# A change to a kernel

A Trainium2 kernel in Tile. Each change is traced through the code before it is run; then its result is given, and at the end why.

## The reference

~~~python
import math
import jax, jax.numpy as jnp
from jax import lax
import numpy as np
D_MODEL = 1024
BATCH = 1
SEQ = 4096
DEPTH = 1
MIX_WIDTH = D_MODEL
CONV_WIDTH = MIX_WIDTH // 2
ATTN_HEADS = 8
HEAD_DIM = (MIX_WIDTH - CONV_WIDTH) // ATTN_HEADS
ATTN_WIDTH = ATTN_HEADS * HEAD_DIM
CONV_K = 3
DILATED_CONFIGS = ((128, 1), (512, 4), (2048, 16))
Q_BLOCK = 128
NUM_BUCKETS = 32
MAX_DISTANCE = 1024
EPS = 1e-6
NEG = -1e30
kernel_name = "hybrid_shortconv_dilated_attn_block"
def rmsnorm(x, w):
    xf = x.astype(jnp.float32)
    y = xf * lax.rsqrt(jnp.mean(xf * xf, axis=-1, keepdims=True) + EPS)
    return (y * w.astype(jnp.float32)).astype(x.dtype)
def t5_bucket(rel):
    half_b = NUM_BUCKETS // 2
    max_exact = half_b // 2
    ret = jnp.where(rel > 0, half_b, 0)
    n = jnp.abs(rel)
    nf = jnp.maximum(n, 1).astype(jnp.float32)
    large = max_exact + (jnp.log(nf / max_exact) / math.log(MAX_DISTANCE / max_exact)
                         * (half_b - max_exact)).astype(jnp.int32)
    large = jnp.minimum(large, half_b - 1)
    return ret + jnp.where(n < max_exact, n, large)
def dilated_window_attention(q, k, v, rel_bias, window, dilation):
    b, s, nh, dh = q.shape
    half = window // (2 * dilation)
    length = s // dilation
    n_blk = -(-length // Q_BLOCK)
    padded = n_blk * Q_BLOCK
    kb_len = Q_BLOCK + 2 * half
    bd = b * dilation
    def to_residue(t):
        t = t.reshape(b, length, dilation, nh, dh)
        return t.transpose(0, 2, 3, 1, 4).reshape(bd, nh, length, dh)
    qr = jnp.pad(to_residue(q), ((0, 0), (0, 0), (0, padded - length), (0, 0)))
    qr = qr.reshape(bd, nh, n_blk, Q_BLOCK, dh)
    pad_kv = ((0, 0), (0, 0), (half, padded - length + half), (0, 0))
    kr = jnp.pad(to_residue(k), pad_kv)
    vr = jnp.pad(to_residue(v), pad_kv)
    key_idx = jnp.arange(n_blk)[:, None] * Q_BLOCK + jnp.arange(kb_len)[None, :]
    kblk = kr[:, :, key_idx]
    vblk = vr[:, :, key_idx]
    logits = jnp.einsum('bhnqd,bhnkd->bhnqk', qr, kblk,
                        preferred_element_type=jnp.float32) * (dh ** -0.5)
    rel = jnp.arange(kb_len)[None, :] - half - jnp.arange(Q_BLOCK)[:, None]
    band = jnp.abs(rel) <= half
    buckets = t5_bucket(jnp.clip(rel, -half, half) * dilation)
    bias = rel_bias[buckets].astype(jnp.float32).transpose(2, 0, 1)
    key_pos = key_idx - half
    key_ok = (key_pos >= 0) & (key_pos < length)
    mask = band[None, :, :] & key_ok[:, None, :]
    logits = jnp.where(mask[None, None], logits + bias[None, :, None], NEG)
    m = jnp.max(logits, axis=-1, keepdims=True)
    p = jnp.exp(logits - m)
    denom = jnp.sum(p, axis=-1, keepdims=True)
    o = jnp.einsum('bhnqk,bhnkd->bhnqd', p, vblk.astype(jnp.float32)) / denom
    lse = (m + jnp.log(denom))[..., 0]
    o = o.reshape(bd, nh, padded, dh)[:, :, :length]
    o = o.reshape(b, dilation, nh, length, dh).transpose(0, 3, 1, 2, 4).reshape(b, s, nh, dh)
    lse = lse.reshape(bd, nh, padded)[:, :, :length]
    lse = lse.reshape(b, dilation, nh, length).transpose(0, 3, 1, 2).reshape(b, s, nh)
    return o, lse
def short_gated_conv(u, gate_b, gate_c, conv_w, conv_b):
    pad = (CONV_K - 1) // 2
    z = lax.conv_general_dilated(gate_c * u, conv_w[:, None, :].astype(u.dtype),
                                 window_strides=(1,), padding=((pad, pad),),
                                 dimension_numbers=('NWC', 'WIO', 'NWC'),
                                 feature_group_count=CONV_WIDTH)
    return gate_b * (z + conv_b.astype(u.dtype))
def setup_inputs(seed: int = 0) -> dict:
    key = jax.random.key(seed)
    ks = jax.random.split(key, 9)
    proj_cols = 4 * CONV_WIDTH + 4 * ATTN_WIDTH
    x = jax.random.normal(ks[0], (BATCH, SEQ, D_MODEL), jnp.float32)
    norm_w = 1.0 + 0.05 * jax.random.normal(ks[1], (D_MODEL,), jnp.float32)
    w_in = jax.random.normal(ks[2], (D_MODEL, proj_cols), jnp.float32) * D_MODEL ** -0.5
    conv_w = jax.random.normal(ks[3], (CONV_K, CONV_WIDTH), jnp.float32) * CONV_K ** -0.5
    conv_b = 0.01 * jax.random.normal(ks[4], (CONV_WIDTH,), jnp.float32)
    q_norm_w = 1.0 + 0.05 * jax.random.normal(ks[5], (HEAD_DIM,), jnp.float32)
    k_norm_w = 1.0 + 0.05 * jax.random.normal(ks[6], (HEAD_DIM,), jnp.float32)
    rel_bias = 0.5 * jax.random.normal(ks[7], (NUM_BUCKETS, ATTN_HEADS), jnp.float32)
    w_out = jax.random.normal(ks[8], (MIX_WIDTH, D_MODEL), jnp.float32) * MIX_WIDTH ** -0.5
    return {"x": x, "norm_w": norm_w, "w_in": w_in, "conv_w": conv_w, "conv_b": conv_b,
            "q_norm_w": q_norm_w, "k_norm_w": k_norm_w, "rel_bias": rel_bias, "w_out": w_out}
def reference(x, norm_w, w_in, conv_w, conv_b, q_norm_w, k_norm_w, rel_bias, w_out):
    b, s, _ = x.shape
    for _layer in range(DEPTH):
        h = rmsnorm(x, norm_w)
        proj = jnp.einsum('bsd,de->bse', h, w_in)
        c, a = CONV_WIDTH, ATTN_WIDTH
        splits = [c, 2 * c, 3 * c, 4 * c, 4 * c + a, 4 * c + 2 * a, 4 * c + 3 * a]
        u, g_b, g_c, z_conv, q, k, v, z_attn = jnp.split(proj, splits, axis=-1)
        y_conv = short_gated_conv(u, g_b, g_c, conv_w, conv_b) * jax.nn.silu(z_conv)
        q = rmsnorm(q.reshape(b, s, ATTN_HEADS, HEAD_DIM), q_norm_w)
        k = rmsnorm(k.reshape(b, s, ATTN_HEADS, HEAD_DIM), k_norm_w)
        v = v.reshape(b, s, ATTN_HEADS, HEAD_DIM)
        outs, lses = [], []
        for window, dilation in DILATED_CONFIGS:
            o_i, lse_i = dilated_window_attention(q, k, v, rel_bias, window, dilation)
            outs.append(o_i)
            lses.append(lse_i)
        mix = jax.nn.softmax(jnp.stack(lses, axis=0), axis=0)
        o = jnp.einsum('gbsh,gbshd->bshd', mix, jnp.stack(outs, axis=0))
        y_attn = o.reshape(b, s, ATTN_WIDTH).astype(x.dtype) * jax.nn.silu(z_attn)
        y = jnp.concatenate([y_conv, y_attn], axis=-1)
        x = x + jnp.einsum('bse,ed->bsd', y, w_out)
    return x
_drawn_inputs = setup_inputs
def setup_inputs(seed=0):
    import zlib
    import numpy as np
    out = dict(_drawn_inputs(seed))
    spreads = {}
    factors = {'conv_b': 8.0, 'q_norm_w': 8.0, 'k_norm_w': 8.0, 'rel_bias': 3.227}
    for name, (base, spread) in spreads.items():
        noise = np.random.default_rng([zlib.crc32(name.encode()), seed]).standard_normal(out[name].shape)
        drawn = base * np.exp(spread * noise) if base else spread * noise
        out[name] = __import__('jax').numpy.asarray(drawn.astype(out[name].dtype))
    for name, factor in factors.items():
        out[name] = (out[name] * factor).astype(out[name].dtype)
    return out
~~~

## The kernel

This version passes the check below. Parts that the changes do not touch are left out, as marked.

~~~python
import math
from contextlib import ExitStack
import concourse.bass as bass
import concourse.tile as tile
from concourse import mybir
from concourse._compat import with_exitstack
import concourse._compat as _compat
def _warn_once_fixed(msg, *args, **kwargs):
    kwargs.pop("level", None)
_compat.warn_once_per_call_stack = _warn_once_fixed
_compat.log.warn_once_per_call_stack = _warn_once_fixed
F32 = mybir.dt.float32
F32R = mybir.dt.float32r
F16 = mybir.dt.float16
I32 = mybir.dt.int32
AF = mybir.ActivationFunctionType
OP = mybir.AluOpType
AX = mybir.AxisListType
PSUM = bass.MemoryType.PSUM
DRAM = bass.MemoryType.DRAM
S = 4096
D = 1024
WC = 4 * D
H = 8
DH = 64
KT = D // 128
NT = S // 128
DILS = (1, 4, 16)
HALF = 64
NBK = 32
EPS = 1e-6
RW = 2 * (DH + 2)
P_SCALE = 16384.0
V_SCALE = 1024.0
QK_SCALE = 1024.0
BIG = 3.0e38
VEC = 383
def dap(t, off, dims):
    return bass.AP(tensor=t.tensor, offset=t.offset + off, ap=[list(d) for d in dims])
@with_exitstack
def tile_hybrid_block(
# ... lines 42 to 47 left out
    conv_b: bass.AP,
    q_norm_w: bass.AP,
    k_norm_w: bass.AP,
    rel_bias: bass.AP,
    w_out: bass.AP,
    onehot: bass.AP,
    out: bass.AP,
):
# ... lines 56 to 59 left out
    dram = ctx.enter_context(tc.tile_pool(name="dram", bufs=1, space=DRAM))
    hT_d = [dram.tile([128, KT, 256], F32, name=f"hT{c}") for c in range(16)]
    qs_d = dram.tile([H, 128, S], F16, name="qs_d")
    ks_d = dram.tile([H, 128, S], F16, name="ks_d")
    v_d = dram.tile([S, H, 128], F16, name="v_d")
    sz_d = dram.tile([S, 512], F32, name="sz_d")
    y_d = dram.tile([4, 128, S], F32, name="y_d")
    o_d = [dram.tile([S, 4, RW], F32, name=f"o_d{g}") for g in range(3)]
    vec_d = dram.tile([H, 3, VEC], F32, name="vec_d")
    bv_d = dram.tile([H, 3, 128, VEC], F32, name="bv_d")
    consts = ctx.enter_context(tc.tile_pool(name="consts", bufs=1))
    wpool = ctx.enter_context(tc.tile_pool(name="wpool", bufs=1))
    stage = [None]
    def bank(n, shape, dt=F32):
        return ps.tile(shape, dt, name=f"bank{n % 8}")
    identf = consts.tile([128, 128], F32, name="identf")
    ident16 = consts.tile([128, 128], F16, name="ident16")
    alpha = consts.tile([128, 1], F32, name="alpha")
    cvec = consts.tile([128, DH], F32, name="cvec")
    cw = consts.tile([128, 4, 4], F32, name="cw")
    wh = [wpool.tile([128, 512], F32R, name=f"wh{i}") for i in range(16)]
    wl = [wpool.tile([128, 512], F32R, name=f"wl{i}") for i in range(16)]
    hbh = [wpool.tile([128, KT, 256], F32R, name=f"hbh{i}") for i in range(2)]
    hbl = [wpool.tile([128, KT, 256], F32R, name=f"hbl{i}") for i in range(2)]
    def split(hi, lo, src, hi_eng, lo_eng):
        if len(hi.shape) == 3 and len(src.shape) == 2:
            src = src.rearrange("p (a b) -> p a b", a=hi.shape[1])
        if hi_eng is nc.scalar:
            nc.scalar.activation(hi, src, AF.Copy)
        else:
            hi_eng.tensor_copy(hi, src)
        lo_eng.tensor_tensor(lo, src, hi.bitcast(F32), op=OP.subtract)
    def stage_in(src):
        st = stage[0].tile([128, 512], F32, name="wst")
        nc.sync.dma_start(st if len(src.ap) == 2 else st.rearrange("p (a b) -> p a b", a=src.ap[1][1]), src)
        return st
    def w_tasks(pieces, ahead=3):
        got = {}
        def dma(n):
            got[n] = stage_in(pieces[n][2])
        def spl(n):
            hi, lo, _, he, le = pieces[n]
            split(hi, lo, got.pop(n), he, le)
        tasks = [lambda n=n: dma(n) for n in range(ahead)]
        for n in range(len(pieces)):
            tasks.append(lambda n=n: spl(n))
            if n + ahead < len(pieces):
                tasks.append(lambda n=n: dma(n + ahead))
        return tasks
    def spaced(tasks, first, gap):
        out = tasks[:4] + [lambda: None] * first
        for n, task in enumerate(tasks[4:]):
            out.append(task)
            if n % 2 or n > 7:
                out += [lambda: None] * gap
        return out
    def run_tasks(tasks, n=None):
        for _ in range(len(tasks) if n is None else min(n, len(tasks))):
            tasks.pop(0)()
    def conv_w_pieces(sweep, g):
        pieces = []
        for kt in range(KT):
            src = dap(w_in, kt * 128 * WC + (2 * sweep + g) * 128, [[WC, 128], [512, 4], [1, 128]])
            pieces.append((wh[g * 8 + kt], wl[g * 8 + kt], src,
                           *((nc.scalar, nc.gpsimd if kt % 2 else nc.vector) if sweep == 0 else (nc.scalar if kt % 2 else nc.vector, nc.gpsimd))))
        return pieces
    def w_out_pieces(g):
        pieces = []
        for i in range(8 * g, 8 * g + 8):
            kt, j = i // 2, i % 2
            src = w_out[kt * 128:(kt + 1) * 128, j * 512:(j + 1) * 512]
            pieces.append((wh[i], wl[i], src, nc.scalar, nc.gpsimd if i % 2 else nc.vector))
        return pieces
    phA = ExitStack()
    stage[0] = phA.enter_context(tc.tile_pool(name="stageA", bufs=4))
    pa = phA.enter_context(tc.tile_pool(name="pa", bufs=1))
    ps = ctx.enter_context(tc.tile_pool(name="ps", bufs=1, space=PSUM))
    wh2 = [pa.tile([128, 512], F32R, name=f"wh2_{i}") for i in range(16)]
    wl2 = [pa.tile([128, 512], F32R, name=f"wl2_{i}") for i in range(16)]
    vinv = pa.tile([128, 512], F32, name="vinv")
    mhalf = pa.tile([128, H], F32, name="mhalf")
    nc.vector.memset(mhalf, -0.5)
    XT = {}
    def load_x(t):
        XT[t] = pa.tile([128, D], F32, name="xt", bufs=2)
        nc.sync.dma_start(XT[t], xf[t * 128:(t + 1) * 128, :])
    load_x(0)
    nwc = pa.tile([128, KT], F32, name="nwc")
    nc.sync.dma_start(nwc, dap(norm_w, 0, [[1, 128], [128, KT]]))
    cq = pa.tile([128, 3, DH], F32, name="cq")
    nc.sync.dma_start(cq[:, 0, :], dap(q_norm_w, 0, [[0, 128], [1, DH]]))
    nc.sync.dma_start(cq[:, 1, :], dap(k_norm_w, 0, [[0, 128], [1, DH]]))
    jp = pa.tile([128, 128], I32, name="wk", bufs=3)
    nc.gpsimd.iota(jp, pattern=[[1, 128]], base=0, channel_multiplier=-1)
    nc.vector.tensor_scalar(identf, jp, 0.0, None, op0=OP.is_equal)
    nc.vector.tensor_copy(ident16, identf)
    ones = pa.tile([128, 128], F32R, name="ones")
    nc.vector.tensor_scalar(ones, jp, 0.0, 1.0, op0=OP.mult, op1=OP.add)
    def w_in_piece(cg, kt):
        return w_in[kt * 128:(kt + 1) * 128, cg * 512:(cg + 1) * 512]
    def w_in_tasks(cg, hi, lo):
        return w_tasks([(hi[kt], lo[kt], w_in_piece(cg, kt), nc.scalar, nc.vector) for kt in range(KT)])
    def rsqrt1(ss, n, scale, tag):
        ms = pa.tile([128, n], F32, name="rs_m" + tag, bufs=4)
        r0 = pa.tile([128, n], F32, name="rs_r" + tag, bufs=4)
        nc.vector.tensor_scalar(ms, ss, scale, EPS, op0=OP.mult, op1=OP.add)
        nc.gpsimd.tensor_tensor(r0, ms, mhalf[:, :n], op=OP.pow)
        return ms, r0
    def rsqrt2(rs, mul):
        ms, r0 = rs
        tt = pa.tile(ms.shape, F32, name=f"rs_t{ms.shape[1]}", bufs=2)
        nc.vector.tensor_tensor(tt, r0, r0, op=OP.mult)
        nc.vector.tensor_tensor(tt, tt, ms, op=OP.mult)
        nc.vector.tensor_scalar(tt, tt, -0.5 * mul, 1.5 * mul, op0=OP.mult, op1=OP.add)
        nc.vector.tensor_tensor(r0, r0, tt, op=OP.mult)
        return r0
    HT = {}
    RX = {}
    def stats1(t):
        sq = pa.tile([128, D], F16, name="xsq")
        ss = pa.tile([128, 1], F32, name="ssx", bufs=2)
        nc.scalar.activation(sq, XT[t], AF.Square, accum_out=ss)
        RX[t] = rsqrt1(ss, 1, 1.0 / D, "x")
    def stats2(t):
        nc.vector.tensor_scalar(XT[t], XT[t], rsqrt2(RX.pop(t), 1.0), None, op0=OP.mult)
    def x_transpose(t):
        half = slice((t % 2) * 128, (t % 2) * 128 + 128)
        hi, lo = hbh[(t // 2) % 2][:, :, half], hbl[(t // 2) % 2][:, :, half]
        for g in range(2):
            p = bank(4 + g, [128, 4, 128])
            h32 = pa.tile([128, 4, 128], F32, name="h32", bufs=3)
            for k in range(4):
                kt = 4 * g + k
                nc.tensor.transpose(p[:, k, :], XT[t][:, kt * 128:(kt + 1) * 128], identf)
            s = slice(4 * g, 4 * g + 4)
            nc.vector.tensor_tensor(h32, p, nwc[:, s, None].to_broadcast([128, 4, 128]), op=OP.mult)
            nc.scalar.activation(hi[:, s], h32, AF.Copy)
            nc.gpsimd.tensor_tensor(lo[:, s], h32, hi[:, s].bitcast(F32), op=OP.subtract)
            nc.sync.dma_start(hT_d[t // 2][:, s, half], h32)
        HT[t] = (hi, lo)
    def mm(ts, j, hi_w, lo_w, between=None):
        out = [bank(j + n, [128, 512]) for n in range(len(ts))]
        for kt in range(KT):
            for p, t in zip(out, ts):
                hi, lo = HT[t]
                nc.tensor.matmul(p, hi[:, kt, :], hi_w[kt], start=kt == 0, stop=False)
                nc.tensor.matmul(p, hi[:, kt, :], lo_w[kt], start=False, stop=False)
                nc.tensor.matmul(p, lo[:, kt, :], hi_w[kt], start=False, stop=kt == KT - 1)
            for task in (between or {}).get(kt, ()):
                task()
        return out
    Q16 = {}
    PQ = {}
    def post_qk1(t, which, p):
        sq = pa.tile([128, 512], F32, name="wk", bufs=3)
        nc.scalar.activation(sq, p, AF.Square)
        ss = pa.tile([128, H], F32, name="ssq", bufs=2)
        nc.vector.tensor_reduce(ss, sq.rearrange("p (h d) -> p h d", h=H), axis=AX.X, op=OP.add)
        PQ[t, which] = (p, rsqrt1(ss, H, 1.0 / DH, "q"))
    def post_qk2(t, which, buf=None):
        p, rs = PQ.pop((t, which))
        r = rsqrt2(rs, 1.0 if which == "q" else QK_SCALE)
        qn = pa.tile([128, H, DH], F32, name="wk", bufs=3)
        nc.vector.tensor_tensor(qn, p.rearrange("p (h d) -> p h d", h=H),
                                r[:, :, None].to_broadcast([128, H, DH]), op=OP.mult)
        if which == "q":
            nc.vector.tensor_tensor(qn, qn, cvec[:, None, :].to_broadcast([128, H, DH]), op=OP.mult)
        q16 = pa.tile([128, H, 128], F16, name="h16" + (buf or which))
        nc.scalar.activation(q16[:, :, 0:DH], qn, AF.Copy)
        nc.vector.tensor_tensor(q16[:, :, DH:128], qn, q16[:, :, 0:DH], op=OP.subtract)
        Q16[t, which] = q16
    def stacks(t, which):
        p = bank(6 + (which == "k"), [128, H, 128], F16)
        q16 = Q16.pop((t, which))
        for h in range(H):
            nc.tensor.transpose(p[:, h, :], q16[:, h, :], ident16)
        e = pa.tile([128, H, 128], F16, name="ste", bufs=2)
        nc.scalar.activation(e, p, AF.Copy)
        dst = qs_d if which == "q" else ks_d
        nc.sync.dma_start(dap(dst, t * 128, [[S, 128], [128 * S, H], [1, 128]]), e)
    def post_v(t, p):
        v16 = pa.tile([128, H, 128], F16, name="h16v")
        v32 = pa.tile([128, 512], F32, name="wk", bufs=3)
        nc.vector.tensor_tensor(v32, p, vs, op=OP.mult)
        pv = v32.rearrange("p (h d) -> p h d", h=H)
        nc.scalar.activation(v16[:, :, 0:DH], pv, AF.Copy)
        nc.vector.tensor_tensor(v16[:, :, DH:128], pv, v16[:, :, 0:DH], op=OP.subtract)
        nc.sync.dma_start(v_d[t * 128:(t + 1) * 128], v16)
    def post_z(t, p):
        sz = pa.tile([128, 512], F32, name="wk", bufs=3)
        nc.scalar.activation(sz, p, AF.Tanh, scale=0.5)
        nc.vector.scalar_tensor_tensor(sz, sz, 1.0, p, op0=OP.add, op1=OP.mult)
        nc.gpsimd.tensor_tensor(sz, sz, vinv, op=OP.mult)
        nc.sync.dma_start(sz_d[t * 128:(t + 1) * 128], sz)
    vs = pa.tile([128, 512], F32, name="vs")
    def w_v_tasks():
        got = {}
        def dma(n):
            got[n] = stage_in(w_in_piece(6, n))
        def spl(n):
            st = got.pop(n)
            nc.scalar.activation(wl2[8 + n], st, AF.Abs, scale=nwc[:, n:n + 1])
            split(wh2[n], wl2[n], st, nc.scalar, nc.vector)
        def fin():
            pcs = bank(7, [128, 512])
            for n in range(KT):
                nc.tensor.matmul(pcs, ones, wl2[8 + n], start=n == 0, stop=n == KT - 1)
            nc.vector.tensor_scalar(vinv, pcs, 1e-30, None, op0=OP.max)
            nc.vector.reciprocal(vs, vinv)
            nc.vector.tensor_scalar(vs, vs, V_SCALE, None, op0=OP.mult)
            nc.vector.tensor_scalar(vinv, vinv, 0.5 / (V_SCALE * P_SCALE), None, op0=OP.mult)
        tasks = [lambda n=n: dma(n) for n in range(3)]
        for n in range(KT):
            tasks.append(lambda n=n: spl(n))
            if n + 3 < KT:
                tasks.append(lambda n=n: dma(n + 3))
        return tasks + [fin]
    rb = pa.tile([NBK + 1, H], F32, name="rb")
    ria = pa.tile([128, 1], F32, name="ria")
    OH = {}
    def bias_load(g):
        if g == 0:
            nc.vector.memset(rb, 1.0)
            nc.sync.dma_start(rb[0:NBK, :], rel_bias)
        OH[g] = pa.tile([128, 512], F32, name="wk", bufs=3)
        nc.sync.dma_start(OH[g][0:NBK + 1, 0:VEC], onehot[:, g, :])
    def bias_rows(g):
        if g == 0:
            nc.vector.reciprocal(ria, alpha)
        oh = OH.pop(g)
        bv = pa.tile([128, 512], F32, name="wk", bufs=3)
        p = bank(4, [128, 512])
        nc.tensor.matmul(p[0:H, 0:VEC], rb, oh[0:NBK + 1, 0:VEC], start=True, stop=True)
        nc.vector.tensor_scalar(bv[0:H, 0:VEC], p[0:H, 0:VEC], ria[0:H, :], BIG, op0=OP.mult, op1=OP.min)
        nc.sync.dma_start(vec_d[:, g, :], bv[0:H, 0:VEC])
    def bias_copies(g):
        nc.sync.dma_start(dap(bv_d, g * 128 * VEC, [[3 * 128 * VEC, H], [VEC, 128], [1, VEC]]),
                          dap(vec_d, g * VEC, [[3 * VEC, H], [0, 128], [1, VEC]]))
    def first_chunk_pieces():
        pieces = []
        for g in range(4):
            s = slice(2 * g, 2 * g + 2)
            pieces.append((hbh[0][:, s], hbl[0][:, s], hT_d[0][:, s], nc.scalar, nc.vector))
        return pieces
    def taps():
        for j in range(3):
            nc.sync.dma_start(cw[:, :, j], dap(conv_w, j * 512, [[1, 128], [128, 4]]))
        nc.sync.dma_start(cw[:, :, 3], dap(conv_b, 0, [[1, 128], [128, 4]]))
    def gains():
        nc.vector.scalar_tensor_tensor(cq[:, 2, :], cq[:, 0, :], -0.125, cq[:, 1, :], op0=OP.mult, op1=OP.mult)
        cab = pa.tile([128, DH], F32, name="cab")
        nc.vector.scalar_tensor_tensor(cab, cq[:, 2, :], -1.0, cq[:, 2, :], op0=OP.mult, op1=OP.max)
        cm = pa.tile([128, 2], F32, name="cm")
        nc.vector.tensor_reduce(cm[:, 0:1], cab, axis=AX.X, op=OP.max)
        nc.vector.tensor_scalar(cm[:, 0:1], cm[:, 0:1], 1e-30, None, op0=OP.max)
        nc.vector.tensor_scalar(alpha, cm[:, 0:1], 1.0 / (QK_SCALE * QK_SCALE), None, op0=OP.mult)
        nc.vector.reciprocal(cm[:, 1:2], cm[:, 0:1])
        nc.vector.tensor_scalar(cvec, cq[:, 2, :], cm[:, 1:2], QK_SCALE, op0=OP.mult, op1=OP.mult)
    WQ, WK, WV, WZ = (wh[0:8], wl[0:8]), (wh[8:16], wl[8:16]), (wh2[0:8], wl2[0:8]), (wh2[8:16], wl2[8:16])
    load_x(1)
    tq = w_in_tasks(4, *WQ)
    run_tasks(tq, 3)
    stats1(0)
    stats1(1)
    stats2(0)
    x_transpose(0)
    stats2(1)
    x_transpose(1)
    run_tasks(tq)
    pq = mm((0, 1), 0, *WQ)
    run_tasks(w_in_tasks(5, *WK))
    pk = mm((0, 1), 2, *WK)
    load_x(2)
    load_x(3)
    tv = w_v_tasks()
    run_tasks(tv, 5)
    post_qk1(0, "q", pq[0])
    post_qk1(1, "q", pq[1])
    gains()
    run_tasks(tv, 4)
    post_qk2(0, "q")
    run_tasks(tv, len(tv) - 1)
    pv = mm((0, 1), 4, *WV)
    post_qk2(1, "q", "v")
    run_tasks(tv)
    stacks(0, "q")
    tz = w_in_tasks(7, *WZ)
    run_tasks(tz, 5)
    post_qk1(0, "k", pk[0])
    post_qk1(1, "k", pk[1])
    stats1(2)
    run_tasks(tz, 4)
    post_qk2(0, "k")
    stats2(2)
    run_tasks(tz)
    stacks(1, "q")
    pz = mm((0, 1), 0, *WZ)
    post_qk2(1, "k", "q")
    post_v(0, pv[0])
    post_v(1, pv[1])
    stacks(0, "k")
    x_transpose(2)
    stacks(1, "k")
    stats1(3)
    stats2(3)
    pq = mm((2,), 2, *WQ)[0]
    post_z(0, pz[0])
    post_z(1, pz[1])
    for t in range(2, NT - 2):
        post_qk1(t, "q", pq)
        x_transpose(t + 1)
        load_x(t + 2)
        post_qk2(t, "q")
        pk = mm((t,), 1, *WK)[0]
        if 6 <= t < 9:
            bias_load(t - 6)
        post_qk1(t, "k", pk)
        stats1(t + 2)
        pv = mm((t,), 2, *WV)[0]
        stacks(t, "q")
        post_qk2(t, "k")
        stats2(t + 2)
        post_v(t, pv)
        pz = mm((t,), 3, *WZ)[0]
        post_z(t, pz)
        if t + 1 < NT - 2:
            pq = mm((t + 1,), 0, *WQ)[0]
        else:
            break
        stacks(t, "k")
        if 6 <= t < 9:
            bias_rows(t - 6)
# ... lines 392 to 395 left out
        if t == 13:
            nc.vector.tensor_scalar(cw, cw, 0.5, None, op0=OP.mult)
    a, b = NT - 2, NT - 1
    tw = w_tasks(first_chunk_pieces() + conv_w_pieces(0, 0) + conv_w_pieces(0, 1), 4)
    run_tasks(tw, 4)
    x_transpose(b)
    nxt = lambda: run_tasks(tw, 2)
    between = {n: [nxt] for n in range(8)}
    between[0] = [lambda: stacks(a - 1, "k")]
    pq = mm((a, b), 0, *WQ, between)
    between = {n: [nxt] for n in range(8)}
    between[0] = [lambda: post_qk1(a, "q", pq[0]), lambda: post_qk1(b, "q", pq[1])]
    between[2].append(lambda: post_qk2(a, "q"))
    between[4].append(lambda: post_qk2(b, "q", "v"))
    pk = mm((a, b), 2, *WK, between)
    between = {n: [nxt] for n in range(8)}
    between[0] = [lambda: post_qk1(a, "k", pk[0]), lambda: post_qk1(b, "k", pk[1]), lambda: stacks(a, "q")]
    between[2].append(lambda: stacks(b, "q"))
    between[2].append(lambda: post_qk2(a, "k"))
    between[4].append(lambda: post_qk2(b, "k", "q"))
    pv = mm((a, b), 4, *WV, between)
    run_tasks(tw)
    between = {0: [lambda: post_v(a, pv[0])], 2: [lambda: stacks(a, "k")], 3: [lambda: post_v(b, pv[1])],
               4: [lambda: stacks(b, "k")]}
    pz = mm((a, b), 0, *WZ, between)
    post_z(a, pz[0])
    post_z(b, pz[1])
    phA.close()
    phB = ExitStack()
    stage[0] = phB.enter_context(tc.tile_pool(name="stageB", bufs=4))
    pb = phB.enter_context(tc.tile_pool(name="pb", bufs=1))
    CO, XR, Y, YC, YA, PR = {}, {}, {}, {}, {}, {}
    def y_src(t):
        return dap(y_d, t * 128, [[S, 128], [128 * S, 4], [1, 128]])
    def y_piece(t):
        at = (slice(None), slice(4 * (t // 2), 4 * (t // 2) + 4), slice((t % 2) * 128, (t % 2) * 128 + 128))
        YC[t] = (hbh[0][at], hbl[0][at])
        return (*YC[t], y_src(t), nc.scalar, nc.gpsimd)
    def conv_half(t, j):
        hi, lo = YC[t]
        PR[t, j] = p = bank((2 * t + j) % 6, [128, 512])
        for kt in range(4):
            w_h, w_l = wh[2 * kt + j], wl[2 * kt + j]
            nc.tensor.matmul(p, hi[:, kt, :], w_h, start=kt == 0, stop=False)
            nc.tensor.matmul(p, hi[:, kt, :], w_l, start=False, stop=False)
            yield
            nc.tensor.matmul(p, lo[:, kt, :], w_h, start=False, stop=False)
            yield
    def y_transpose(t):
        ya = Y.pop(t)
        YA[t] = p = bank(6 + t % 2, [128, 4, 128])
        for j in range(4):
            nc.tensor.transpose(p[:, j, :], ya[:, 2 * j:2 * j + 2, :], identf)
    def join(t, ot, sz, tiles):
        nm, dn = ot[:, :, :, DH], ot[:, :, :, DH + 1]
        mn, w, dd, den, *a = tiles
        mn, den = mn[:, 0], den[:, 0]
        nc.vector.tensor_tensor(mn, nm[:, 0], nm[:, 1], op=OP.min)
        nc.vector.tensor_tensor(mn, mn, nm[:, 2], op=OP.min)
        nc.vector.tensor_tensor(w, mn[:, None, :].to_broadcast([128, 3, H]), nm, op=OP.subtract)
        nc.scalar.activation(w, w, AF.Exp)
        nc.vector.tensor_tensor(dd, w, dn, op=OP.mult)
        nc.vector.tensor_tensor(den, dd[:, 0], dd[:, 1], op=OP.add)
        nc.vector.tensor_tensor(den, den, dd[:, 2], op=OP.add)
        nc.vector.reciprocal(mn, den)
        nc.vector.tensor_tensor(w, w, mn[:, None, :].to_broadcast([128, 3, H]), op=OP.mult)
        for g in range(3):
            eng = nc.gpsimd if g == 2 else nc.vector
            eng.tensor_tensor(a[g], ot[:, g, :, 0:DH], w[:, g, :, None].to_broadcast([128, H, DH]), op=OP.mult)
        nc.vector.tensor_tensor(a[0], a[0], a[1], op=OP.add)
        nc.vector.tensor_tensor(a[0], a[0], a[2], op=OP.add)
# ... lines 467 to 469 left out
    def c_first():
# ... lines 471 to 476 left out
        sm = pb.tile([128, 256], F32, name="cu")
        tiles, at = [], 0
        for n in (1, 3, 3, 1):
            tiles.append(sm[:, at:at + n * H].rearrange("p (n h) -> p n h", n=n))
            at += n * H
        for g in range(3):
            ja = stage[0].tile([128, 512], F32, name="wst") if g == 2 else pb.tile([128, 2, 256], F32, name="hb32", bufs=2)
            ja = ja if g == 2 else ja.rearrange("p a b -> p (a b)")
            tiles.append(ja.rearrange("p (h e) -> p h e", h=H))
        first["args"] = (0, ot, m2[:, 0:512], tiles)
    HP = {}
    def load_h(n, g):
        if n < 32:
            h32 = pb.tile([128, 2, 256], F32, name="hb32", bufs=2)
            nc.sync.dma_start(h32, hT_d[n % 16][:, 2 * g:2 * g + 2])
            HP[n, g] = h32
    def split_h(n, g):
        if n < 32:
            s = slice(2 * g, 2 * g + 2)
            split(hbh[n % 2][:, s], hbl[n % 2][:, s], HP.pop((n, g)), nc.vector, nc.gpsimd)
    MB, GB = {}, {}
    bg = []
    todo = []
    def conv_tail(c, cg, m, gt):
        w = 257 if c == 15 else 256
        cc = ctile("cc", 257, 2)
        k = cw[:, cg, :]
        a = 1 if c == 0 else 0
        t0 = c * 256 - 1
        def f0():
            nc.vector.tensor_scalar(cc[:, :w], m[:, 0:w], k[:, 0:1], k[:, 3:4], op0=OP.mult, op1=OP.add)
        def f1():
            nc.vector.scalar_tensor_tensor(cc[:, :w], m[:, 1:1 + w], k[:, 1:2], cc[:, :w], op0=OP.mult, op1=OP.add)
        def f2():
            nc.vector.scalar_tensor_tensor(cc[:, :w], m[:, 2:2 + w], k[:, 2:3], cc[:, :w], op0=OP.mult, op1=OP.add)
            nc.gpsimd.tensor_tensor(cc[:, :w], cc[:, :w], gt[:, :w], op=OP.mult)
        def f3():
            nc.sync.dma_start(y_d[cg, :, t0 + a:t0 + w], cc[:, a:w])
        return [f0, f1, f2] + [lambda: None] * 10 + [f3]
    load_h(1, 0)
    load_h(1, 1)
    early = {}
    for name, w, bufs in (("mb0", 259, 2), ("gb0", 257, 2), ("cu", 256, 1), ("ct", 256, 1), ("cc", 257, 2)):
        early[name] = pb.tile([128, w], F32, name=name, bufs=bufs)
    def ctile(name, w, bufs=1):
        return early.pop(name) if name in early else pb.tile([128, w], F32, name=name, bufs=bufs)
    def conv_gen():
        ne = 0
        for n in range(32):
            sweep, c = divmod(n, 16)
            hi, lo = hbh[n % 2], hbl[n % 2]
            for g in range(2):
                cg = 2 * sweep + g
                m = ctile(f"mb{g}", 259, 2)
                gt = ctile(f"gb{g}", 257, 2)
                if c == 0:
                    if g == 1:
                        run_tasks(bg)
                    nc.vector.memset(m[:, 0:2], 0.0)
                    nc.vector.memset(gt[:, 0:1], 0.0)
# ... lines 537 to 541 left out
                MB[g], GB[g] = m, gt
                cu = ct = None
                for e, j in enumerate((0, 2, 3, 1)):
                    p = bank((2, 0, 1)[ne % 3], [128, 256])
                    ne += 1
                    for kt in range(KT):
                        wj = slice(j * 128, j * 128 + 128)
                        w_h, w_l = wh[g * 8 + kt][:, wj], wl[g * 8 + kt][:, wj]
                        nc.tensor.matmul(p, w_h, hi[:, kt, :], start=kt == 0, stop=False)
                        nc.tensor.matmul(p, w_h, lo[:, kt, :], start=False, stop=False)
                        nc.tensor.matmul(p, w_l, hi[:, kt, :], start=False, stop=kt == KT - 1)
                        if kt < KT - 1:
                            yield
                    if j == 0:
# ... lines 556 to 559 left out
                    elif j == 3:
                        ct = ctile("ct", 256)
                        nc.scalar.activation(ct, p, AF.Tanh, scale=0.5)
                        nc.vector.scalar_tensor_tensor(ct, ct, 1.0, p, op0=OP.add, op1=OP.mult)
                    else:
                        nc.vector.tensor_tensor(gt[:, 1:257], p, ct, op=OP.mult)
                        todo.extend(conv_tail(c, cg, m, gt))
                    if g == 0:
                        split_h(n + 1, e)
                        load_h(n + 1 + (e + 2) // 4, (e + 2) % 4)
                    yield
                if c == 15:
                    run_tasks(bg)
                    pieces = conv_w_pieces(1, g) if sweep == 0 else w_out_pieces(g)
                    bg.extend(spaced(w_tasks(pieces, 4), 6, 1))
                if n == 30 and g == 1:
                    bg.extend(spaced(w_tasks([y_piece(t) for t in range(4)], 4), 6, 1))
        c_first()
        for t, j in ((0, 0), (0, 1), (1, 0)):
            yield from conv_half(t, j)
    dense = conv_gen()
    state = dict(done=False, owed=0.0)
    def fill(n):
        state["owed"] += n
        while state["owed"] >= 1.0 and not state["done"]:
            state["owed"] -= 1.0
            if bg:
                bg.pop(0)()
            if todo:
                todo.pop(0)()
            try:
                next(dense)
            except StopIteration:
                state["done"] = True
    qs = [pb.tile([128, S], F16, name=f"qs{i}") for i in range(2)]
    ks = [pb.tile([128, S], F16, name=f"ks{i}") for i in range(2)]
    kx = [pb.tile([128, S], F16, name=f"kx{i}") for i in range(2)]
    bt = pb.tile([128, 4, 2, 256], F32, name="bt")
    def b_slot(pr, g):
        return 3 if pr == 3 and g == 1 else g
    def load_bias(pr, g):
        for i in range(2):
            nc.sync.dma_start(bt[:, b_slot(pr, g), i, :], dap(bv_d, ((2 * pr + i) * 3 + g) * 128 * VEC + 127, [[VEC - 1, 128], [1, 256]]))
    def load_stacks(pr, a, b):
        c = slice(a, b)
        for i in range(2):
            h = 2 * pr + i
            nc.sync.dma_start(qs[i][:, c], qs_d[h, :, c])
            nc.sync.dma_start(ks[i][:, c], ks_d[h, :, c])
            nc.sync.dma_start(kx[i][0:64, c], ks_d[h, 64:128, c])
            nc.sync.dma_start(kx[i][64:128, c], ks_d[h, 0:64, c])
    VR = H * 128
    def v_rows(pr, tok, dims):
        return dap(v_d, tok * VR + pr * 256, dims)
    def load_v(pr, g, grp):
        d = DILS[g]
        vt = pb.tile([128, 12, 256], F16, name="vt", bufs=2)
# ... lines 617 to 654 left out
    VT, OT, ST = {}, {}, {}
    def cols(d, r, a, n):
        return slice(r + d * a, r + d * (a + n - 1) + 1, d)
    def qk(u):
        U = units[u]
        if U["b"] == 0:
            OT[U["gi"]] = pb.tile([128, 8, 2, DH + 2], F32, name="ot", bufs=2)
        p = bank(3 if u % 2 else 6, [128, 2, 256])
        qc, kc = cols(U["d"], U["r"], U["q0"], 128), cols(U["d"], U["r"], U["k0"], U["kn"])
        for i in range(2):
            nc.tensor.matmul(p[:, i, 0:U["kn"]], qs[i][:, qc], ks[i][:, kc], start=True, stop=False)
            nc.tensor.matmul(p[:, i, 0:U["kn"]], qs[i][:, qc], kx[i][:, kc], start=False, stop=True)
        ST[u] = p
    def logits(u):
        U = units[u]
        ot, kn, p = OT[U["gi"]], U["kn"], ST[u]
        L = pb.tile([128, 2, 256], F32, name="L", bufs=3)
        for i in range(2):
            nc.vector.tensor_tensor_reduce(
                out=L[:, i, 0:kn], in0=p[:, i, 0:kn], in1=bt[:, b_slot(U["pr"], U["g"]), i, U["b0"]:U["b0"] + kn],
                scale=alpha, scalar=BIG, op0=OP.add, op1=OP.min, accum_out=ot[:, U["b"], i, DH:DH + 1])
        ST[u] = L
    def exps(u):
        U = units[u]
        ot, kn, b, L = OT[U["gi"]], U["kn"], U["b"], ST[u]
        for i in range(2):
            nc.scalar.activation(L[:, i, 0:kn], L[:, i, 0:kn], AF.Exp, scale=-1.0,
                                 bias=ot[:, b, i, DH:DH + 1], accum_out=ot[:, b, i, DH + 1:DH + 2])
    def tr(u):
        L = ST[u]
        p = bank(4 if u % 2 else 7, [128, 2, 2, 128])
        for j, c0 in enumerate(units[u]["cut"]):
            for i in range(2):
                nc.tensor.transpose(p[:, j, i, :], L[:, i, c0:c0 + 128], identf)
        ST[u] = p
    def p_hi(u):
        hi = pb.tile([128, 2, 2, 128], F16, name="ph", bufs=2)
        nc.scalar.activation(hi, ST[u], AF.Copy, scale=P_SCALE)
        ST[u] = (ST[u], hi)
    def p_lo(u):
        p, hi = ST[u]
        lo = pb.tile([128, 2, 2, 128], F16, name="pl", bufs=2)
        nc.vector.scalar_tensor_tensor(lo, p, P_SCALE, hi, op0=OP.mult, op1=OP.subtract)
        ST[u] = (hi, lo)
    def av(u):
        U = units[u]
        hi, lo = ST.pop(u)
# ... lines 702 to 714 left out
    def o_sum(u):
        U = units[u]
        ot = OT[U["gi"]]
        o = ot[:, U["b"], :, 0:DH]
        nc.vector.tensor_tensor(o, o, ST.pop(u)[:, :, 0:DH], op=OP.add)
    def o_store(gi):
        U = units[8 * gi]
# ... lines 722 to 736 left out
    NU = len(units)
# ... lines 738 to 744 left out
    for u in range(NU):
        U = units[u]
# ... lines 747 to 801 left out
    pc = ctx.enter_context(tc.tile_pool(name="pc", bufs=1))
    def c_load(t):
        r = slice(t * 128, (t + 1) * 128)
        ot = pc.tile([128, 3, H, DH + 2], F32, name="co", bufs=3)
        for g in range(3):
            nc.sync.dma_start(ot[:, g].rearrange("p h e -> p (h e)"), o_d[g][r].rearrange("p a e -> p (a e)"))
        sz = pc.tile([128, 512], F32, name="csz", bufs=3)
        nc.sync.dma_start(sz, sz_d[r])
        CO[t] = (ot, sz)
    def xr_load(t):
        XR[t] = pc.tile([128, D], F32, name="cxr", bufs=4)
        nc.sync.dma_start(XR[t], xf[t * 128:(t + 1) * 128])
    def y_load(t):
        Y[t] = pc.tile([128, 4, 128], F32, name="cyc", bufs=3)
        nc.sync.dma_start(Y[t], y_src(t))
    def conv_part(t):
        hi = pc.tile([128, 4, 128], F32R, name="ych", bufs=3)
        lo = pc.tile([128, 4, 128], F32R, name="ycl", bufs=3)
        split(hi, lo, Y.pop(t), nc.scalar, nc.gpsimd)
        YC[t] = (hi, lo)
    def join_tiles():
        return ([pc.tile([128, n, H], F32, name=f"jn{i}", bufs=2) for i, n in enumerate((1, 3, 3, 1))]
                + [pc.tile([128, H, DH], F32, name=f"ja{g}", bufs=2) for g in range(3)])
    def y_split(t):
        p = YA.pop(t)
        hi = pc.tile([128, 4, 128], F32R, name="yah", bufs=2)
        lo = pc.tile([128, 4, 128], F32R, name="yal", bufs=2)
        split(hi, lo, p, nc.scalar, nc.vector)
        YA[t] = (hi, lo)
    def attn_half(t):
        res = pc.tile([128, D], F32, name="res", bufs=2)
        hi, lo = YA.pop(t)
# ... lines 834 to 887 left out
_INS = ['x', 'norm_w', 'w_in', 'conv_w', 'conv_b', 'q_norm_w', 'k_norm_w', 'rel_bias', 'w_out']
_OUTS = [((1, 4096, 1024), 'float32')]
def kernel(**inputs):
# ... lines 891 to 898 left out
    for name, a in named:
        arrays[f"in_{name}_dram"] = a
        args.append(nc.dram_tensor(f"in_{name}_dram", a.shape, _mybir.dt.from_np(a.dtype), kind="ExternalInput").ap())
    for i, (shape, dtype) in enumerate(_OUTS):
        dt = _mybir.dt.from_np(_np.dtype(dtype))
        args.append(nc.dram_tensor(f"out_{i}_dram", shape, dt, kind="ExternalOutput").ap())
# ... lines 905 to 907 left out
    got = tuple(r.results[0][f"out_{i}_dram"] for i in range(len(_OUTS)))
    return got[0]
~~~

## The check

Each version is built for the chip and then run in the instruction-level simulator with its race detector on. The run must end, and the outputs must be finite and agree with the reference within bounds. A version can fail by a data race, a semaphore race, a deadlock, NaN or inf, wrong values, a read of memory that it has not written, or a refusal by the build. The simulator fills memory that was never written with NaN and refuses most reads of bytes that still belong to an earlier tile. Tile gives a tile its slot at its first write; tiles of one tag take their slots in the order in which the code first writes them, while other ready work may be reordered; a deadlock over slots is found when the kernel is built.

## Change 1, to the kernel above

~~~diff
--- before.py
+++ after.py
@@ -146,9 +146,7 @@
     load_x(0)
     nwc = pa.tile([128, KT], F32, name="nwc")
     nc.sync.dma_start(nwc, dap(norm_w, 0, [[1, 128], [128, KT]]))
-    cq = pa.tile([128, 3, DH], F32, name="cq")
-    nc.sync.dma_start(cq[:, 0, :], dap(q_norm_w, 0, [[0, 128], [1, DH]]))
-    nc.sync.dma_start(cq[:, 1, :], dap(k_norm_w, 0, [[0, 128], [1, DH]]))
+    load_x(1)
     jp = pa.tile([128, 128], I32, name="wk", bufs=3)
     nc.gpsimd.iota(jp, pattern=[[1, 128]], base=0, channel_multiplier=-1)
     nc.vector.tensor_scalar(identf, jp, 0.0, None, op0=OP.is_equal)
@@ -157,8 +155,6 @@
     nc.vector.tensor_scalar(ones, jp, 0.0, 1.0, op0=OP.mult, op1=OP.add)
     def w_in_piece(cg, kt):
         return w_in[kt * 128:(kt + 1) * 128, cg * 512:(cg + 1) * 512]
-    def w_in_tasks(cg, hi, lo):
-        return w_tasks([(hi[kt], lo[kt], w_in_piece(cg, kt), nc.scalar, nc.vector) for kt in range(KT)])
     def rsqrt1(ss, n, scale, tag):
         ms = pa.tile([128, n], F32, name="rs_m" + tag, bufs=4)
         r0 = pa.tile([128, n], F32, name="rs_r" + tag, bufs=4)
@@ -182,7 +178,7 @@
         RX[t] = rsqrt1(ss, 1, 1.0 / D, "x")
     def stats2(t):
         nc.vector.tensor_scalar(XT[t], XT[t], rsqrt2(RX.pop(t), 1.0), None, op0=OP.mult)
-    def x_transpose(t):
+    def x_transpose(t, eng=nc.gpsimd):
         half = slice((t % 2) * 128, (t % 2) * 128 + 128)
         hi, lo = hbh[(t // 2) % 2][:, :, half], hbl[(t // 2) % 2][:, :, half]
         for g in range(2):
@@ -194,19 +190,21 @@
             s = slice(4 * g, 4 * g + 4)
             nc.vector.tensor_tensor(h32, p, nwc[:, s, None].to_broadcast([128, 4, 128]), op=OP.mult)
             nc.scalar.activation(hi[:, s], h32, AF.Copy)
-            nc.gpsimd.tensor_tensor(lo[:, s], h32, hi[:, s].bitcast(F32), op=OP.subtract)
+            eng.tensor_tensor(lo[:, s], h32, hi[:, s].bitcast(F32), op=OP.subtract)
             nc.sync.dma_start(hT_d[t // 2][:, s, half], h32)
         HT[t] = (hi, lo)
-    def mm(ts, j, hi_w, lo_w, between=None):
+    def mm(ts, j, hi_w, lo_w, between=None, run=1):
         out = [bank(j + n, [128, 512]) for n in range(len(ts))]
-        for kt in range(KT):
-            for p, t in zip(out, ts):
+        for k0 in range(0, KT, run):
+            for n, (p, t) in enumerate(zip(out, ts)):
                 hi, lo = HT[t]
-                nc.tensor.matmul(p, hi[:, kt, :], hi_w[kt], start=kt == 0, stop=False)
-                nc.tensor.matmul(p, hi[:, kt, :], lo_w[kt], start=False, stop=False)
-                nc.tensor.matmul(p, lo[:, kt, :], hi_w[kt], start=False, stop=kt == KT - 1)
-            for task in (between or {}).get(kt, ()):
-                task()
+                for kt in range(k0, k0 + run):
+                    nc.tensor.matmul(p, hi[:, kt, :], hi_w[kt], start=kt == 0, stop=False)
+                    nc.tensor.matmul(p, hi[:, kt, :], lo_w[kt], start=False, stop=False)
+                    nc.tensor.matmul(p, lo[:, kt, :], hi_w[kt], start=False, stop=kt == KT - 1)
+                    if n == len(ts) - 1:
+                        for task in (between or {}).get(kt, ()):
+                            task()
         return out
     Q16 = {}
     PQ = {}
@@ -252,28 +250,32 @@
         nc.gpsimd.tensor_tensor(sz, sz, vinv, op=OP.mult)
         nc.sync.dma_start(sz_d[t * 128:(t + 1) * 128], sz)
     vs = pa.tile([128, 512], F32, name="vs")
-    def w_v_tasks():
+    def w_steps():
+        W = ((4, wh[0:8], wl[0:8]), (5, wh[8:16], wl[8:16]), (6, wh2[0:8], wl2[0:8]), (7, wh2[8:16], wl2[8:16]))
+        pieces = [(cg, kt, hi[kt], lo[kt]) for cg, hi, lo in W for kt in range(KT)]
         got = {}
         def dma(n):
-            got[n] = stage_in(w_in_piece(6, n))
-        def spl(n):
+            if n < len(pieces):
+                got[n] = stage_in(w_in_piece(*pieces[n][:2]))
+        def step(n):
+            cg, kt, hi, lo = pieces[n]
             st = got.pop(n)
-            nc.scalar.activation(wl2[8 + n], st, AF.Abs, scale=nwc[:, n:n + 1])
-            split(wh2[n], wl2[n], st, nc.scalar, nc.vector)
-        def fin():
-            pcs = bank(7, [128, 512])
-            for n in range(KT):
-                nc.tensor.matmul(pcs, ones, wl2[8 + n], start=n == 0, stop=n == KT - 1)
-            nc.vector.tensor_scalar(vinv, pcs, 1e-30, None, op0=OP.max)
-            nc.vector.reciprocal(vs, vinv)
-            nc.vector.tensor_scalar(vs, vs, V_SCALE, None, op0=OP.mult)
-            nc.vector.tensor_scalar(vinv, vinv, 0.5 / (V_SCALE * P_SCALE), None, op0=OP.mult)
-        tasks = [lambda n=n: dma(n) for n in range(3)]
+            if cg == 6:
+                nc.scalar.activation(wl2[8 + kt], st, AF.Abs, scale=nwc[:, kt:kt + 1])
+            split(hi, lo, st, nc.scalar, nc.gpsimd if n % 3 == 2 and n > 8 else nc.vector)
+            dma(n + 4)
+        for n in range(4):
+            dma(n)
+        return [lambda n=n: step(n) for n in range(len(pieces))]
+    def v_sums():
+        pcs = bank(7, [128, 512])
         for n in range(KT):
-            tasks.append(lambda n=n: spl(n))
-            if n + 3 < KT:
-                tasks.append(lambda n=n: dma(n + 3))
-        return tasks + [fin]
+            nc.tensor.matmul(pcs, ones, wl2[8 + n], start=n == 0, stop=n == KT - 1)
+        nc.vector.tensor_scalar(vinv, pcs, 1e-30, None, op0=OP.max)
+    def v_scales():
+        nc.vector.reciprocal(vs, vinv)
+        nc.vector.tensor_scalar(vs, vs, V_SCALE, None, op0=OP.mult)
+        nc.vector.tensor_scalar(vinv, vinv, 0.5 / (V_SCALE * P_SCALE), None, op0=OP.mult)
     rb = pa.tile([NBK + 1, H], F32, name="rb")
     ria = pa.tile([128, 1], F32, name="ria")
     OH = {}
@@ -316,53 +318,49 @@
         nc.vector.reciprocal(cm[:, 1:2], cm[:, 0:1])
         nc.vector.tensor_scalar(cvec, cq[:, 2, :], cm[:, 1:2], QK_SCALE, op0=OP.mult, op1=OP.mult)
     WQ, WK, WV, WZ = (wh[0:8], wl[0:8]), (wh[8:16], wl[8:16]), (wh2[0:8], wl2[0:8]), (wh2[8:16], wl2[8:16])
-    load_x(1)
-    tq = w_in_tasks(4, *WQ)
-    run_tasks(tq, 3)
+    tw = w_steps()
+    cq = pa.tile([128, 3, DH], F32, name="cq")
+    nc.sync.dma_start(cq[:, 0, :], dap(q_norm_w, 0, [[0, 128], [1, DH]]))
+    nc.sync.dma_start(cq[:, 1, :], dap(k_norm_w, 0, [[0, 128], [1, DH]]))
+    step = lambda: run_tasks(tw, 1)
     stats1(0)
     stats1(1)
     stats2(0)
-    x_transpose(0)
+    x_transpose(0, nc.vector)
+    run_tasks(tw, 2)
     stats2(1)
-    x_transpose(1)
-    run_tasks(tq)
-    pq = mm((0, 1), 0, *WQ)
-    run_tasks(w_in_tasks(5, *WK))
-    pk = mm((0, 1), 2, *WK)
+    run_tasks(tw, 2)
+    x_transpose(1, nc.vector)
+    run_tasks(tw, 4)
+    pq = mm((0, 1), 0, *WQ, {kt: [step] for kt in range(KT)}, 4)
+    between = {kt: [step] for kt in range(KT)}
+    between[0].append(lambda: post_qk1(0, "q", pq[0]))
+    between[1].append(lambda: post_qk1(1, "q", pq[1]))
+    between[2].append(gains)
+    between[3].append(lambda: post_qk2(0, "q"))
+    between[5].append(lambda: post_qk2(1, "q", "v"))
+    pk = mm((0, 1), 2, *WK, between)
     load_x(2)
     load_x(3)
-    tv = w_v_tasks()
-    run_tasks(tv, 5)
-    post_qk1(0, "q", pq[0])
-    post_qk1(1, "q", pq[1])
-    gains()
-    run_tasks(tv, 4)
-    post_qk2(0, "q")
-    run_tasks(tv, len(tv) - 1)
-    pv = mm((0, 1), 4, *WV)
-    post_qk2(1, "q", "v")
-    run_tasks(tv)
-    stacks(0, "q")
-    tz = w_in_tasks(7, *WZ)
-    run_tasks(tz, 5)
-    post_qk1(0, "k", pk[0])
-    post_qk1(1, "k", pk[1])
-    stats1(2)
-    run_tasks(tz, 4)
-    post_qk2(0, "k")
-    stats2(2)
-    run_tasks(tz)
-    stacks(1, "q")
-    pz = mm((0, 1), 0, *WZ)
-    post_qk2(1, "k", "q")
-    post_v(0, pv[0])
-    post_v(1, pv[1])
-    stacks(0, "k")
-    x_transpose(2)
-    stacks(1, "k")
-    stats1(3)
-    stats2(3)
-    pq = mm((2,), 2, *WQ)[0]
+    between = {kt: [step] for kt in range(KT)}
+    between[0] += [lambda: post_qk1(0, "k", pk[0]), lambda: stacks(0, "q")]
+    between[1].append(lambda: post_qk1(1, "k", pk[1]))
+    between[2].append(lambda: stacks(1, "q"))
+    between[3].append(lambda: post_qk2(0, "k"))
+    between[5].append(lambda: post_qk2(1, "k", "q"))
+    pv = mm((0, 1), 0, *WV, between)
+    v_sums()
+    between = {kt: [step] for kt in range(KT)}
+    between[0].append(lambda: stacks(0, "k"))
+    between[1].append(lambda: stats1(2))
+    between[2].append(lambda: stats2(2))
+    between[3] += [lambda: x_transpose(2), v_scales]
+    between[4] += [lambda: stacks(1, "k"), lambda: stats1(3)]
+    between[5].append(lambda: post_v(0, pv[0]))
+    between[6].append(lambda: stats2(3))
+    between[7].append(lambda: post_v(1, pv[1]))
+    pz = mm((0, 1), 2, *WZ, between)
+    pq = mm((2,), 0, *WQ)[0]
     post_z(0, pz[0])
     post_z(1, pz[1])
     for t in range(2, NT - 2):
~~~

### Trace

1. Hunks in order.
   - `cq` and its two loads move below `w_steps()`; `load_x(1)` moves up (tag `xt`, bufs=2).
   - `w_in_tasks` goes.
   - `x_transpose` takes `eng` for the `lo` subtract.
   - `mm` gains `run`, and tasks fire only for the last tile of `ts`.
   - `w_v_tasks` becomes `w_steps` (32 pieces, tag `wst`, bufs=4), `v_sums` (bank 7) and `v_scales`.
   - The start sequence for tiles 0 to 3 is rewritten with `between` dictionaries. Banks: pq 0,1; pk 2,3; pv 0,1; pz 2,3; next pq 0.

2. `cq` and `load_x`. `gains` is the first reader of `cq`, in the pk call at kt=2, and both DMAs into rows 0 and 1 are written before that; row 2 is written by `gains` itself. `XT[0]` and `XT[1]` fill the two `xt` slots. `load_x(2)` comes after `x_transpose(0)` and `x_transpose(1)` in the code, so its slot is free by then.

3. `mm` loop with run=4, two tiles. k0=0: tile 0 takes kt 0..3, then tile 1 takes kt 0..3 with tasks after each; k0=4 repeats this for 4..7. Start is at kt==0 and stop at kt==7 for each tile. The two accumulation groups sit in separate banks 0 and 1, so one group's opening matmul cannot clear the other's written bits; the Trainium skill's PSUM page limits that clearing to the bank written. Tasks fired: 8. With run=1 the tile order and tasks match the old loop: 8 tasks again. With a single tile, n equals len(ts)-1 at once.

4. Staging slots. `w_steps()` issues dma 0..3 into four `wst` slots. Step n reads `got.pop(n)` and then calls `dma(n + 4)`, so tile 4 waits for the readers of tile 0, all earlier in the code. Step 27 issues dma 31; steps 28..31 issue none. No slot cycle appears.

5. Engine for the split. `nc.gpsimd if n % 3 == 2 and n > 8` subtracts SBUF from SBUF, with no PSUM operand, so it is legal. `x_transpose(0, nc.vector)` also works on SBUF `h32` and `hi`.

6. Count of steps against weights. Before pq: 2+2+4 = 8 steps, pieces 0..7, which are `wh[0:8]`, `wl[0:8]` (WQ). During pq: pieces 8..15, WK, all written before pk. During pk: pieces 16..23, WV, into `wh2[0:8]`, `wl2[0:8]`, ready before pv. During pv: pieces 24..31, WZ, ready before pz. During pz: `run_tasks` with an empty list takes `min(1, 0)` and does nothing. Every projection has its weights in time.

7. Who else uses those buffers? For cg == 6, steps 16..23 run `nc.scalar.activation(wl2[8 + kt], st, AF.Abs, scale=nwc[:, kt:kt + 1])`, so `wl2[8..15]` hold |w_v| scaled by the norm weight after pk. The only intended reader is `v_sums`, with `nc.tensor.matmul(pcs, ones, wl2[8 + n], ...)`. Is anything written to `wl2[8..15]` between them? `W` lists `(7, wh2[8:16], wl2[8:16])`, so step 24 has lo = `wl2[8]`, and step 31 has lo = `wl2[15]`.

8. Position of those steps. Step 24 fires from `between[0]` of `pv = mm((0, 1), 0, *WV, between)` and step 31 from `between[7]`. `v_sums()` is called on the line after that mm. Each of the eight absolute-value tiles is therefore overwritten by the low part of w_z before any read. In the old code, `run_tasks(tv)` ran `fin` before `tz = w_in_tasks(7, *WZ)` was even made. Tile keeps program order on one buffer, so the subtract into `wl2[8]` is ordered after the Abs write, and the `v_sums` matmul after the subtract. There is no race here; the data are simply the wrong ones.

9. Numbers. `pcs` becomes the signed column sum of 1024 residues `src - hi`. If the high part were exact, the residue would be zero; otherwise w is about 0.03 and the residue is a small fraction of it, with random sign. About half the columns are then non-positive, and `tensor_scalar(vinv, pcs, 1e-30, None, op0=OP.max)` gives 1e-30 there. `v_scales` makes vs = 1e30 × 1024, about 1e33, finite in fp32. Positive columns, with a sum around 1e-4 or so, still give vs near 1e7.

10. Following vs onward. `post_v(0, pv[0])` forms `v32 = p * vs`, about 1e33 for p near 1. `nc.scalar.activation(v16[:, :, 0:DH], pv, AF.Copy)` stores this in F16, whose largest finite value is 65504, so the high half is inf. The low half is `v32 - inf`, that is -inf. The right column sum, near 25, would have given v32 of at most a few hundred. `v_d` then carries infinities. Attention multiplies them by probabilities and sums high and low halves, giving inf minus inf or 0 × inf, hence NaN. The later tiles use the same `vs`, so all of V is affected.

11. Could `vinv` cancel it? `post_z` multiplies by `vinv` about 1e-30 × 0.5/(V_SCALE·P_SCALE), but an infinity times a small number remains infinity, and NaN remains.

12. Remaining places, briefly. `h16q` is taken by `post_qk2(0,"q")`, read by `stacks(0,"q")` in pv kt=0, and reused by `post_qk2(1,"k","q")` at kt=5. `h16v` is read by `stacks(1,"q")` at kt=2 and then reused by `post_v(0)` in pz kt=5. Banks 0,1 of pq are last read in pk kt=5, before pv writes them; banks 2,3 of pk in pv kt=5, before pz; pv's banks in pz kt=7, before the next pq. Bank 7 holds `pcs` until its max, which precedes `stacks(0,"k")`. `x_transpose(2)` writes `hbh[1]`, while tiles 0 and 1 live in `hbh[0]`. `v_scales` at kt=3 precedes `post_v` at kt=5. All of these close by code order.

13. Weighing. Nothing found suggests a build refusal, race or deadlock. The overwrite of `wl2[8:16]` before `v_sums` is certain on every schedule, and it drives the F16 cast of V past its range. The forecast is inf and then NaN; finite wrong values would need a cast that saturates.

Verdict before the run: it produces NaN or inf (chance of passing: 3 in 100).

### Result

The version produced NaN or inf.

~~~text
NonfiniteError: h16v_772 has 65392 nonfinite elements, 99.7802734375%
~~~

## Trying a fix

Steps 7 and 8 found it; `h16v_772` is `v16` of `post_v`, and 65392 is 99.78% of 65536, its high half of 128 × 8 × 64. `v_sums` must read `wl2[8:16]` between steps 23 and 24, so it belongs before `pv`.

~~~diff
--- before.py
+++ after.py
@@ -349,6 +349,6 @@
     between[3].append(lambda: post_qk2(0, "k"))
     between[5].append(lambda: post_qk2(1, "k", "q"))
+    v_sums()
     pv = mm((0, 1), 0, *WV, between)
-    v_sums()
     between = {kt: [step] for kt in range(KT)}
     between[0].append(lambda: stacks(0, "k"))
~~~

Step 23 fires at kt=7 of pk, so all eight absolute-value tiles are complete before the moved call, and the w_z writes into `wl2[8:16]` then wait for its matmuls. Bank 7 has no earlier user still open, and its next, `stacks(0, "k")`, follows the max. `vinv` is untouched until `v_scales`. The remaining risk is a second fault in the rewritten start that the infinities hid; the code order of banks and slots shows none. Chance of passing: 90 in 100.

The patched version passed the check.

The run confirms that reading `wl2[8:16]` before piece 24 removes the non-finite values, and no second fault showed in the rewritten start. The patch cures the fault by moving one call and keeps the interleaved loading. "Steps 23 and 24" in the cause, and "Step 23" in the forecast, are calls of `step` in `w_steps`, not steps of the trace. The pass settles nothing about a chip.

## Why change 1 failed

The rule comes from the code: where one buffer has two uses, the first must be read before the second writes it. Tile orders the accesses as written, so no race appears. Before the change, `fin` stood in the task list ahead of `w_in_tasks(7, *WZ)`, and that call order alone protected the sums. A chip would compute from the same wrong scale, so it is harmed too (not run).

The trace in hindsight. The forecast was right, and by the real cause. Steps 7 and 8 decided it, and steps 9 and 10 carried it to the F16 overflow; all four hold. The recount agrees: 8 pieces before pq, 8 in each of the pq, pk and pv calls, 1e30 × 1024 = 1.024e33, 1024 / 1e-4 about 1e7. The residue sum near 1e-4 was an estimate; the message, with 99.78% non-finite rather than half, supports that positive columns overflow as well. The patched version keeps the slot and tag uses that step 12 went through. It opens bank 7 earlier, before pv, but still ahead of `stacks(0, "k")`, and its pass bears those uses out for the simulator only.

To carry over. When weight loading is merged into one interleaved sequence, list every buffer that serves as temporary storage before its final contents, and check that its reader is called before the piece that overwrites it; Tile keeps the written order even when that order computes the wrong thing.
